# A change to a kernel

A Trainium2 kernel in raw Bass. Each change is traced through the code before it is run; then its result is given, and at the end why.

## The inputs

From the reference program:

~~~python
D_MODEL = 1024
BATCH = 1
SEQ = 256
DEPTH = 1
N_META = 16
S5_GROUP = 16
S5_GROUPS = 32
S5_WIDTH = S5_GROUP * S5_GROUPS
S5_STATE = 64
DT_MIN = 0.001
DT_MAX = 0.1
HG_HEADS = 4
HG_HEAD_DIM = 128
HG_WIDTH = HG_HEADS * HG_HEAD_DIM
CHUNK = 64
N_BRANCH = 2
IN_WIDTH = S5_WIDTH + 4 * HG_WIDTH + N_BRANCH * D_MODEL
IN_SPLITS = (S5_WIDTH, S5_WIDTH + HG_WIDTH, S5_WIDTH + 2 * HG_WIDTH,
             S5_WIDTH + 3 * HG_WIDTH, S5_WIDTH + 4 * HG_WIDTH)
N_EXPERTS = 32
TOP_K = 4
D_EXPERT = D_MODEL
SWIGLU_ALPHA = 1.702
SWIGLU_LIMIT = 7.0
MOE_BLOCK = 256
EPS = 1e-6
kernel_name = "hybrid_s5_hgrn2_moe_meta"
~~~

The reference program's inputs, by name, type and shape:

~~~text
x: float32 [1, 256, 1024]
meta_tokens: float32 [16, 1024]
norm1_gain: float32 [1, 1024]
w_in: float32 [1, 1024, 4608]
s5_lambda_re: float32 [1, 32, 64]
s5_lambda_im: float32 [1, 32, 64]
s5_log_dt: float32 [1, 32]
s5_b_re: float32 [1, 32, 64, 16]
s5_b_im: float32 [1, 32, 64, 16]
s5_c_re: float32 [1, 32, 16, 64]
s5_c_im: float32 [1, 32, 16, 64]
s5_d: float32 [1, 32, 16]
s5_w_glu: float32 [1, 512, 512]
hgrn_lb_logits: float32 [2, 512]
hgrn_norm_gain: float32 [1, 512]
w_branch_s5: float32 [1, 512, 1024]
w_branch_hgrn: float32 [1, 512, 1024]
w_out: float32 [1, 1024, 1024]
norm2_gain: float32 [1, 1024]
w_router: float32 [1, 1024, 32]
b_router: float32 [1, 32]
w_gate_up: float32 [1, 32, 1024, 2048]
b_gate_up: float32 [1, 32, 2048]
w_down: float32 [1, 32, 1024, 1024]
b_down: float32 [1, 32, 1024]
final_norm_gain: float32 [1024]
~~~

## The kernel

This version passes the check below. Parts that the changes do not touch are left out, as marked.

~~~python
from contextlib import ExitStack
import numpy as np
import concourse.bass as bass
from concourse import mybir
F32 = mybir.dt.float32
I32 = mybir.dt.int32
U32 = mybir.dt.uint32
ALU = mybir.AluOpType
ACT = mybir.ActivationFunctionType
AX = mybir.AxisListType.X
P = 128
META, SEQ = 16, 256
# ... lines 13 to 20 left out
TT = SEQ // P
# ... lines 22 to 26 left out
UP, DOWN = 4, 2
PIECES = UP + DOWN
PC = 4096
PLACES = 10
HEAD, ROUND = 2, 5
# ... lines 32 to 69 left out
def build(nc, a, out):
    with ExitStack() as ctx:
# ... lines 72 to 77 left out
        x = sb("x", [P, TT, D])
# ... lines 79 to 87 left out
        ix = sb("ix", [P, TT, 8], U32)
# ... lines 89 to 117 left out
        v_a = at(ringf, L1, TT, W5)
# ... lines 119 to 129 left out
        NT = TOK
        work = [at(ringf, B0 + i * NT, NT) for i in range(17)]
        AHEAD = 3
        waves = [at(w_mix, 6144 + 3 * NT * i, 3, NT) for i in range(AHEAD)]
        turns, rnd = ([at(w_mix, 6144 + NT * (3 * AHEAD + AHEAD * j + i), NT) for i in range(AHEAD)] for j in range(2))
# ... lines 135 to 181 left out
        y_out = at(mixed, 0, TT, D)
# ... lines 183 to 192 left out
        ysl = at(mixed, 5632, 512)
        ctr = at(cst, C_MASK, SEQ)
        ctr_last = at(mixed, D, SEQ)
        pick = at(cst, C_MASK + 256, TT, SLOTS)
        pickw = at(cst, C_MASK + 384, TT, 2, SLOTS)
# ... lines 198 to 201 left out
        ps = [banks[i // 2][:, 512 * (i % 2):512 * (i % 2) + 512] for i in range(8)]
        lg, ex, mask = ([rout[:, 64 * j + 32 * t:64 * j + 32 * t + E] for t in range(TT)] for j in range(3))
        mx = [rout[:, 320 + 8 * t:328 + 8 * t] for t in range(TT)]
        nmx = [rout[:, 336 + t:337 + t] for t in range(TT)]
        den = [rout[:, 338 + t:339 + t] for t in range(TT)]
        ixf = [rout[:, 340 + 4 * t:344 + 4 * t] for t in range(TT)]
# ... lines 208 to 213 left out
        j3 = rout[0:E, 576:576 + 3 * EXTRA]
        half = rout[0:1, 636:638]
        slT = rout[0:E, 640:640 + SEQ]
        wtT = rout[0:E, 896:896 + SEQ]
        islot = at(rout, 1152, TT, ITEMS + 2)
        iwt = at(rout, 1264, TT, ITEMS + 2)
        lgq = at(rout, 896, TT, P)
        slot, wt = ([table[:, t, 0:E] for t in range(TT)] for table in (islot, iwt))
        s = {}
        for n in """consts xload0 xload1 meta rows ident_in gain1_turned gain1_ready s5rows bload cload branch5_w branchh_w out_w expert_rows
                    router_w lastgain win0 win0_rest win1 out_stored
                    ones_set u_moved xs_ready turned_x xnT_ready turned_m
                    rows_turned s5rows_turned s5cols_ready s5r_exp s5r_ang s5r_sin s5r_v
                    bz_ready b_turned b_laid c_turned c_laid
                    proj proj_free bu bu_free ph rounded sines xs5 ysum
                    gelu_in gelu_sig g5_ready glu_mm glu_sig q_sig og_sig logf
                    kq_ready kc_ready og_gated c_ready decay_in decay_out level_in level_mm level_used diag_mm
                    eb_out kh_in kh_exp kh_ready kh_turned khT_ready st_mm st1_ready stot_ready
                    qe_ready o_mm o2_ready ms_mm yh_ready y5_ready gate_sig br_mm mrg_ready wo_mm
                    logit_mm logits_in exped mask_ready
                    rank_mm slot_ready tr_mm cnt_ready start_mm oh_ready item_mm idx_ready
                    rms_out pcol_in xm_ready ohb_used mixed sum_turned sumT_ready wrt_ready inv_ready count_ready og_used first_picks
# ... lines 236 to 242 stand in the diff
        win_d = a["w_in"].rearrange("l (k p) n -> p (l k) n", p=P)
        gu_d = a["w_gate_up"].rearrange("l e (i p u j) n -> p (l e i) u (j n)", i=UP // 2, p=P, u=2)
        gu2_d = a["w_gate_up"].rearrange("l e (i p j) n -> p (l e i) (j n)", i=UP // 2, p=P)
        dn_d = a["w_down"].rearrange("l e (p i q) n -> p (l e) i (q n)", i=DOWN, p=P)
        dn2_d = a["w_down"].rearrange("l e (p q) n -> p (l e) (q n)", p=P)
        GROUPS = [0, 2, 1, 3, 4, 5, 6, 7, 8]
        NG = len(GROUPS)
        V_GROUP = 3
        SUM_PARTS = (NG, 0)
        PROJ = [(n, m) for n in range(NG) for m in range(3 if GROUPS[n] == V_GROUP else 4)]
        PROJ.insert(PROJ.index((V_GROUP + 1, 1)), SUM_PARTS)
        LOOP_TILES = [(3, 1), (2, 1), (2, 1), (1, 2), (2, 1), (2, 1), (2, 1), (2, 0)]
        def load_piece(q, e, r, i=None):
            i, place = r % PIECES if i is None else i, r % PLACES
            if i < UP:
                q.dma_start(home(place).rearrange("p (a n) -> p a n", a=1), gu_d[:, bass.ds(e * (UP // 2) + i // 2, 1), i % 2, :])\
                    .then_inc(landed[place], 16)
            else:
                q.dma_start(home(place).rearrange("p (a n) -> p a n", a=1), dn_d[:, bass.ds(e, 1), i - UP, :])\
                    .then_inc(landed[place], 16)
        def load_half(q, e, r, half, signal):
            i, cols = r % PIECES, slice(PC // 2 * half, PC // 2 * (half + 1))
            src = gu_d[:, e * (UP // 2) + i // 2:e * (UP // 2) + i // 2 + 1, i % 2, cols] if i < UP else dn_d[:, e:e + 1, i - UP, cols]
            q.dma_start(home(r % PLACES)[:, cols].rearrange("p (a n) -> p a n", a=1), src).then_inc(signal, 16)
        def load_pair(q, e, r):
            i, place = r % PIECES, r % PLACES
            src = gu2_d[:, bass.ds(e * (UP // 2) + i // 2, 1), :] if i < UP else dn2_d[:, bass.ds(e, 1), :]
            q.dma_start(home(place, 2).rearrange("p (a n) -> p a n", a=1), src).then_inc(landed[place], 16)
        ALONE = PLACES + ROUND * PIECES
        LAST_ALONE = ALONE - UP - PIECES
        BEFORE_LAST = HEAD + ROUND - 2
        LAST_SLOTS = [(j, i) for j in range(2) for i in range(UP)] + [(j, UP + i) for j in range(2) for i in range(DOWN)]
        def slot_of(m, i, last):
            if last and m >= BEFORE_LAST:
# ... lines 277 to 294 stand in the diff
        block = ctx.enter_context(nc.Block())
        @block.sync
        def _(sp):
            for t in range(TT):
                sp.dma_start(x[:, t, :], x_d[:, t, :]).then_inc(s["xload%d" % t], 16)
            for n in range(NG):
                if n >= 2:
                    sp.wait_ge(s["proj"], 1 + max(q for q, tile in enumerate(PROJ) if tile[0] == n - 2))
                g = GROUPS[n]
                if n == 0:
                    sp.dma_start(win[0][:, :, 0:256], win_d[:, :, g * 512:g * 512 + 256]).then_inc(s["win0"], 16)
                    sp.dma_start(win[0][:, :, 256:512], win_d[:, :, g * 512 + 256:(g + 1) * 512]).then_inc(s["win0_rest"], 16)
                    sp.dma_start(cst[:, P:C_ALL], a["shape_consts"][:, P:C_ALL]).then_inc(s["consts"], 16)
                else:
                    sp.dma_start(win[n % 2], win_d[:, :, g * 512:(g + 1) * 512]).then_inc(s["win%d" % (n % 2)], 16)
                if n == 0:
                    sp.dma_start(bre, a["s5_b_re"].rearrange("l (i g) p h -> (g p) (l i) h", g=2)).then_inc(s["bload"], 16)
                    sp.dma_start(bim, a["s5_b_im"].rearrange("l (i g) p h -> (g p) (l i) h", g=2)).then_inc(s["bload"], 16)
                    sp.dma_start(cn[:, 0], a["s5_c_re"].rearrange("l (t g) h p -> (g h) (l t) p", t=4)).then_inc(s["cload"], 16)
                    sp.dma_start(cn[:, 1], a["s5_c_im"].rearrange("l (t g) h p -> (g h) (l t) p", t=4)).then_inc(s["cload"], 16)
                if n == 2:
                    sp.dma_start(w_glu, a["s5_w_glu"].rearrange("l (k p) n -> p (l k) n", p=P)).then_inc(s["branch5_w"], 16)
# ... lines 317 to 329 left out
            sp.dma_start(w_lo, w_out_d[:, :, 0:D // 2]).then_inc(s["out_w"], 16)
            for b in range(2):
                sp.dma_start(w_hi[:, b], w_out_d[:, :, D // 2 + D // 4 * b:D // 2 + D // 4 * (b + 1)]).then_inc(s["out_w"], 16)
            sp.wait_ge(s["o_mm"], 1)
            for r in (0, 1, 2):
                load_piece(sp, 0, r)
            sp.wait_ge(s["og_used"], 1)
            load_piece(sp, 1, 7)
            sp.wait_ge(s["yh_ready"], 2)
            sp.dma_start(wrt, a["w_router"].rearrange("l (k p) n -> p (l k) n", p=P)).then_inc(s["router_w"], 16)
            sp.dma_start(brt, a["b_router"].to_broadcast([P, E])).then_inc(s["router_w"], 16)
            sp.wait_ge(s["br_mm"], 8)
            for r in (3, 4):
                load_piece(sp, 0, r)
            sp.wait_ge(s["br_mm"], 16)
            load_piece(sp, 0, 5)
            sp.wait_ge(s["mrg_ready"], 4)
            sp.dma_start(parked.rearrange("p (a n) -> p a n", a=1), gu_d[:, 5:6, 0, 0:PC // 2]).then_inc(s["parked_in"], 16)
            sp.wait_ge(s["ysl_ready"], 1)
            for h in range(2):
                sp.dma_start(ysl[SLOTS * h:SLOTS * h + E, :],
                             a["b_down"].rearrange("l e n -> (l e) n")[:, 512 * h:512 * h + 512]).then_inc(s["down_bias"], 16)
# ... lines 352 to 367 stand in the diff
                load_piece(sp, r // PIECES, r)
            sp.wait_ge(s["idx_ready"], 1)
            rounds = sp.value_load(idx[0:1, ITEMS + 2:ITEMS + 3], min_val=(E - HEAD) // ROUND, max_val=(ITEMS - HEAD) // ROUND)
            def load_last_two(q):
                for n, (j, i) in enumerate(LAST_SLOTS):
                    r = BEFORE_LAST * PIECES + n
                    if i in (0, UP):
                        e = sp.value_load(idx[0:1, bass.ds(q * ROUND + BEFORE_LAST + j, 1)], min_val=0, max_val=E - 1)
                    sp.wait_ge(s["piece_used"], q * (ROUND * PIECES) + (r - PLACES + 1))
                    if n + 1 < len(LAST_SLOTS):
                        load_piece(sp, e, r, i)
                        continue
                    for half, landing_of in ((0, landed[r % PLACES]), (1, s["last_half"])):
                        cols = slice(PC // 2 * half, PC // 2 * (half + 1))
                        sp.dma_start(home(r % PLACES)[:, cols].rearrange("p (a n) -> p a n", a=1), dn_d[:, bass.ds(e, 1), i - UP, cols])\
                            .then_inc(landing_of, 16)
            def load_more(q, lo, hi, last=False):
                e = None
                for r in range(lo, hi):
                    if e is None or r % PIECES == 0:
                        e = sp.value_load(idx[0:1, bass.ds(q * ROUND + r // PIECES, 1)], min_val=0, max_val=E - 1)
                    if not in_pair(r) or (last and r >= LAST_ALONE):
                        sp.wait_ge(s["piece_used"], q * (ROUND * PIECES) + (r - PLACES + 1))
                        load_piece(sp, e, r)
                    elif r % 2 == 0:
                        sp.wait_ge(s["piece_used"], q * (ROUND * PIECES) + (r - PLACES + 2))
                        load_pair(sp, e, r)
            last_round = sp.value_load(idx[0:1, ITEMS + 3:ITEMS + 4], min_val=(E - HEAD) // ROUND - 1, max_val=(ITEMS - HEAD) // ROUND - 1)
            with sp.Fori(1, last_round) as q:
                load_more(q, PLACES, ALONE)
            load_more(last_round, PLACES, BEFORE_LAST * PIECES, True)
            load_last_two(last_round)
            sp.wait_ge(s["piece_used"], rounds * (ROUND * PIECES) + (HEAD * PIECES - PLACES + 1))
            sp.dma_start(fgain, a["final_norm_gain"].rearrange("(o n) -> o n", o=1).to_broadcast([P, D])).then_inc(s["lastgain"], 16)
            for t in range(TT):
# ... lines 403 to 406 left out
            sp.wait_ge(s["out_stored"], 16 * 2 * TT)
# ... lines 408 to 424 left out
        def _(act):
            n_ach = [0]
            def link(ins):
                n_ach[0] += 1
                ins.then_inc(s["ach"], 1)
                act.wait_ge(s["ach"], n_ach[0])
            def f(o, i, fn, **k):
                return nc.scalar.activation(o, i, fn, **k)
# ... lines 433 to 437 left out
            def mean_root(v, n, bias=None):
                return f(v, v, ACT.Sqrt, scale=1.0 / D, bias=zero_c[0:n, 2:3] if bias is None else bias)
            nc.scalar.preload_act_table(ACT.Sqrt)
            act.wait_ge(s["var_in"], 1)
            mean_root(small[:, 4:5], P).then_inc(s["root_out"], 1)
            act.wait_ge(s["xload1"], 16)
            link(f(xsq[1], x[:, 1, :], ACT.Square, accum_out=small[:, 5:6]))
            mean_root(small[:, 5:6], P).then_inc(s["root_out"], 1)
            act.wait_ge(s["meta"], 16)
            link(f(xmn, xm[:, :], ACT.Square, accum_out=small[0:META, 8:9]))
            mean_root(small[0:META, 8:9], META).then_inc(s["root_out"], 1)
# ... lines 449 to 461 left out
            def turns_of(i):
# ... lines 463 to 465 left out
                link(f(turns[n], steps, ACT.Identity, scale=s5c[:, 1, i:i + 1]))
                f(rnd[n], turns[n], ACT.Identity, bias=zero_c[:, 3:4]).then_inc(s["ph"], 1)
            def sines_of(i):
                act.wait_ge(s["rounded"], i + 1)
                if i >= AHEAD:
                    act.wait_ge(s["wave_free"], i - AHEAD + 1)
# ... lines 472 to 480 left out
            def proj_copy(dst, rows=P):
# ... lines 482 to 484 left out
                if dst.free_size() == TOK:
                    f(dst[:, 0:META], ps[n % 2][:, SEQ:TOK], ACT.Copy)
                    f(dst[:, META:TOK], ps[n % 2][:, 0:SEQ], ACT.Copy).then_inc(s["proj_free"], 1)
                    return
                f(dst, ps[n % 2][0:rows, 0:dst.free_size()], ACT.Copy).then_inc(s["proj_free"], 1)
# ... lines 490 to 514 left out
            for i in range(ST):
                before, after = LOOP_TILES[i // 2]
                if i == ST - 2:
                    act.wait_ge(s["acol"], 1)
# ... lines 519 to 533 left out
                if i == 0:
                    act.wait_ge(s["c_turned"], 1)
                    for c in range(2):
                        last = f(blk[:, 2 + c, :, :], ps[6 + c][:, :].rearrange("p (a n) -> p a n", a=4), ACT.Copy)
# ... lines 538 to 582 left out
            def lay_sum(n, t, lo, hi, bank):
                act.wait_ge(s["sum_turned"], n)
                f(sumT[:, lo:hi, t * P:(t + 1) * P], ps[bank][:, 0:(hi - lo) * P].rearrange("p (a n) -> p a n", a=hi - lo), ACT.Copy)\
                    .then_inc(s["sumT_ready"], 1)
            def lay_parts(n, t):
                act.wait_ge(s["logit_parts"], n)
                f(lgq[:, t, :], ps[(1, 5)[t]][:, P:2 * P], ACT.Copy).then_inc(s["logit_laid"], 1)
            lay_sum(1, 0, 0, 4, 4)
            lay_sum(2, 1, 0, 4, 5)
            act.wait_ge(s["var_in"], 2)
            mean_root(small[:, 32:33], P).then_inc(s["root_out"], 1)
            lay_sum(3, 0, 4, 8, 6)
            lay_parts(1, 1)
            lay_parts(2, 0)
            lay_sum(4, 1, 4, 6, 7)
            lay_sum(5, 1, 6, 8, 4)
            act.wait_ge(s["var_in"], 3)
            mean_root(small[:, 33:34], P, small[:, 36:37]).then_inc(s["root_out"], 1)
            act.wait_ge(s["logits_in"], TT)
            for t in range(TT):
                f(ex[t], lg[t], ACT.Exp, bias=nmx[t]).then_inc(s["exped"], 1)
            nc.scalar.preload_act_table(ACT.Sigmoid)
            def lay_gathered(w, bank):
                act.wait_ge(s["gathered"], w + 1)
                f(xgS, ps[bank][:, :], ACT.Copy).then_inc(s["xgs_ready"], 1)
            lay_gathered(0, 6)
            def combine_parts(w, bank=0, dst=ctr):
                act.wait_ge(s["ct_mm"], w + 1)
                f(dst, ps[bank][:, 0:SEQ], ACT.Copy).then_inc(s["ct_ready"], 1)
            combine_parts(0, 3)
            def one_item(w):
                act.wait_ge(s["gate_in"], w + 1)
                f(sgm, gt, ACT.Sigmoid, scale=1.702).then_inc(s["gate_sg"], 1)
                lay_gathered(w + 1, 2)
# ... lines 617 to 629 stand in the diff
            lay_gathered(last_item, 2)
            combine_parts(last_item)
            act.wait_ge(s["gate_in"], n_items)
            f(sgm, gt, ACT.Sigmoid, scale=1.702).then_inc(s["gate_sg"], 1)
            nc.scalar.preload_act_table(ACT.Sqrt)
            combine_parts(n_items, dst=ctr_last)
# ... lines 636 to 642 stand in the diff
                f(small[:, 40 + t:41 + t], small[:, 40 + t:41 + t], ACT.Sqrt, scale=1.0 / D, bias=zero_c[:, 2:3])\
                    .then_inc(s["root_out"], 1)
        @block.tensor
        def _(pe):
            def mm(o, l, r, start, stop):
                return nc.tensor.matmul(o, l, r, start=start, stop=stop, skip_group_check=True)
            def tr(o, i, n=P):
                return nc.tensor.transpose(o, i, ident[0:n, 0:n])
            def keep_warm(n, bank=2):
                for _ in range(n):
                    mm(ps[bank][:, 0:P], ones[:, :], ones[:, :], True, True)
            pe.wait_ge(s["ones_set"], 1)
            keep_warm(14, 7)
            pe.wait_ge(s["ident_in"], 32)
            tr(ps[6][:, 0:8], grow1[:, :], 8).then_inc(s["gain1_turned"], 1)
            for t in range(TT):
                pe.wait_ge(s["xs_ready"], t + 1)
                for k in range(KD):
                    last = tr(ps[2 * t + k // 4][:, (k % 4) * P:(k % 4 + 1) * P], xs[t][:, k * P:(k + 1) * P])
                last.then_inc(s["turned_x"], 1)
                keep_warm(3 - t, 7)
            n_proj = [0]
            def proj_tile(n, m):
                q = n_proj[0]
                n_proj[0] += 1
                if (n, m) == SUM_PARTS:
                    pe.wait_ge(s["proj_free"], PROJ.index((V_GROUP, 2)) + 1)
# ... lines 670 to 718 left out
            pe.wait_ge(s["x0_ready"], 1)
# ... lines 720 to 781 left out
            def level(n):
# ... lines 783 to 786 left out
                for j in range(8):
                    col = qk[:, j * P:(j + 1) * P]
                    if n == 0:
                        last = mm(ps[2][0:64, j * 64:(j + 1) * 64], col[:, 0:64], col[:, 64:P], j == 0, j == 7)
                        continue
                    if n == 1:
                        for b in (0, 64):
                            last = mm(ps[3][b:b + 32, j * 32:(j + 1) * 32], col[:, b:b + 32], col[:, b + 32:b + 64], j == 0, j == 7)
                        continue
# ... lines 796 to 833 left out
            for h in range(HEADS):
                for c in range(TT):
# ... lines 836 to 880 left out
            def logit_groups(t, lo, hi, ready):
# ... lines 882 to 885 left out
                last.then_inc(s["logit_parts"], 1)
            def add_groups(n, t, stop):
                pe.wait_ge(s["logit_laid"], n)
# ... lines 889 to 895 left out
            def gather_part(t):
                for h in range(2):
                    last = mm(ps[6][SLOTS * h:SLOTS * (h + 1), :], pick[:, t, :], x[:, t, 512 * h:512 * h + 512],
                              t == 0, t == TT - 1)
# ... lines 900 to 915 left out
            turn_sum(4, 1, 4, 6, 7)
            add_groups(2, 1, False)
            pe.wait_ge(s["mask_ready"], 1)
            mm(ps[1][:, 64:64 + E], tri, mask[0], True, True).then_inc(s["rank_mm"], 1)
            turn_sum(5, 1, 6, 8, 4)
            logits(1, 4, 6, 4)
            logits(1, 6, 8, 5).then_inc(s["logit_mm"], 1)
            pe.wait_ge(s["first_picks"], 1)
            gather_part(0)
            keep_warm(2)
            pe.wait_ge(s["mask_ready"], 2)
            mm(ps[5][:, 64:64 + E], tri, mask[1], True, False)
            mm(ps[5][:, 64:64 + E], ones[:, :], mask[0], False, True).then_inc(s["rank_mm"], 1)
            for t in range(TT):
                last = mm(ps[3][0:E, 0:1], mask[t], ones[:, 0:1], t == 0, t == TT - 1)
            last.then_inc(s["rank_mm"], 1)
            keep_warm(1)
            pe.wait_ge(s["pick_ready"], 1)
            gather_part(1).then_inc(s["gathered"], 1)
            pe.wait_ge(s["expert_rows"], 64)
            pe.wait_ge(s["ohb_ready"], 1)
# ... lines 937 to 943 stand in the diff
                pe.wait_ge(s["slot_ready"], 1)
                pe.wait_ge(s["count_ready"], 1)
                for t in range(TT):
                    tr(ps[2][0:E, t * P:(t + 1) * P], slot[t])
                    last = tr(ps[2][0:E, (2 + t) * P:(3 + t) * P], wt[t])
# ... lines 949 to 955 stand in the diff
                    mm(o[:, 0:EXTRA], slT[:, t * P:(t + 1) * P], further, True, False)
                    mm(o[:, 0:EXTRA], neg, ohc, False, True)
                    mm(o[:, 64:64 + EXTRA], wtT[:, t * P:(t + 1) * P], further, True, True)
                mm(ps[2][0:1, 2 * P:2 * P + EXTRA], cst[0:E, C_PI:C_PI + 1], further, True, True).then_inc(s["item_mm"], 1)
            def gather(w, bank):
                pe.wait_ge(s["pick_ready"], w + 1)
                pe.wait_ge(s["ysl_ready"], w)
                for t in range(TT):
                    for h in range(2):
                        last = mm(ps[bank][SLOTS * h:SLOTS * (h + 1), :], pick[:, t, :], x[:, t, 512 * h:512 * h + 512],
                                  t == 0, t == TT - 1)
                last.then_inc(s["gathered"], 1)
            def turn_gathered(w, bank):
                pe.wait_ge(s["xgs_ready"], w + 1)
                for j in range(4):
                    last = tr(ps[bank][:, j * P:(j + 1) * P], xgS.rearrange("p (c j) -> p j c", j=4)[:, j, :])
                last.then_inc(s["xg_turned"], 1)
            def turn_last(w1, bank=0):
                pe.wait_ge(s["w_pickw"], w1)
                for t in range(TT):
                    last = tr(ps[bank][:, t * P:(t + 1) * P], pickw[:, t, :, :].rearrange("p a b -> p (a b)"))
                last.then_inc(s["ct_mm"], 1)
            def add_last(w, first=False, weights=ctr):
                pe.wait_ge(s["ct_ready"], w + 1)
                pe.wait_ge(s["ysl_ready"], w + 1)
                for t, sm in ((0, "comb0"), (1, "comb1")):
                    for b in range(2):
                        hs = slice(SLOTS * b, SLOTS * (b + 1))
                        last = mm(ps[(6, 4)[t] + b][:, :], weights[hs, t * P:(t + 1) * P], ysl[hs, :], first, True)
                    last.then_inc(s[sm], 1)
            turn_gathered(0, 7)
            add_bias(1).then_inc(s["ohb_used"], 1)
            def add_tokens(t, b):
# ... lines 989 to 996 stand in the diff
                return home(r % PLACES)
            def gate_up(m, w, q=None, last=False):
                pe.wait_ge(s["xg_ready"], w + 1)
                if m > 0:
                    pe.wait_ge(s["ohb_ready"], w + 1)
                    pe.wait_ge(s["ct_ready"], w + 1)
                    add_bias(0)
                    add_bias(1).then_inc(s["ohb_used"], 1)
                for i in range(UP):
                    piece = landed_piece(m, i, q, last).rearrange("p (j b c h x) -> p j b h c x", j=2, b=2, h=2, x=8)
                    for j in range(2):
                        weights = piece[:, j]
                        if q is None and j == 0 and m * PIECES + i == PARKED:
                            pe.wait_ge(s["parked_in"], 16)
                            weights = parked.rearrange("p (b c h x) -> p b h c x", b=2, h=2, x=8)
                        for b in range(2):
# ... lines 1013 to 1030 stand in the diff
                for c in range(4):
                    end = tr(ps[3][:, c * P:(c + 1) * P], up.rearrange("p (c q) -> p q c", q=4)[:, c, :])
                end.then_inc(s["h_turned"], 1)
            def down(m, w, q=None, last=False, pieces=range(DOWN)):
                pe.wait_ge(s["hT_ready"], w + 1)
                for i in pieces:
                    piece = landed_piece(m, UP + i, q, last)
                    for c in range(4):
                        if last and m > BEFORE_LAST and i == DOWN - 1 and c == 2:
                            pe.wait_ge(s["last_half"], 16)
# ... lines 1041 to 1060 stand in the diff
                gate_up(BEFORE_LAST, w0, q, True)
                gather(w1, 2)
                add_last(w0)
                turn_h(w0)
                turn_gathered(w1, 1)
                turn_last(pe.snap(w0 + 2))
                gate_up(BEFORE_LAST + 1, w1, q, True)
                down(BEFORE_LAST, w0, q, True, range(1))
                turn_h(w1)
                turn_last(pe.snap(w1 + 2))
                down(BEFORE_LAST, w0, q, True, range(1, DOWN))
                add_last(w1)
                down(BEFORE_LAST + 1, w1, q, True)
            for m in range(HEAD + ROUND):
                item(m)
            pe.wait_ge(s["count_ready"], 1)
            n_rounds = pe.value_load(idx[0:1, ITEMS + 2:ITEMS + 3], min_val=(E - HEAD) // ROUND, max_val=(ITEMS - HEAD) // ROUND)
            last_round = pe.value_load(idx[0:1, ITEMS + 3:ITEMS + 4], min_val=(E - HEAD) // ROUND - 1, max_val=(ITEMS - HEAD) // ROUND - 1)
            with pe.Fori(1, last_round) as q:
                for m in range(HEAD, HEAD + ROUND):
                    item(m, q)
# ... lines 1082 to 1087 stand in the diff
            n_dch = [0]
            V = nc.vector
            def link(ins):
                n_dch[0] += 1
                ins.then_inc(s["dch"], 1)
                dve.wait_ge(s["dch"], n_dch[0])
            def tt(o, i0, i1, op):
                return V.tensor_tensor(out=o, in0=i0, in1=i1, op=op)
            def ts(o, i, s1, s2, op0, op1=None):
                return V.tensor_scalar(o, i, s1, s2, op0, op1) if op1 is not None else V.tensor_scalar(o, i, s1, None, op0)
            def stt(o, i0, sc, i1, op0, op1):
                return V.scalar_tensor_tensor(out=o, in0=i0, scalar=sc, in1=i1, op0=op0, op1=op1)
            def wide(col, n):
                return col.unsqueeze(2).to_broadcast([col.shape[0], col.shape[1], n])
            MU, AD, SU = ALU.mult, ALU.add, ALU.subtract
            V.memset(zero_c[:, 0:1], 0.0)
            V.memset(zero_c[:, 2:3], EPS)
            V.memset(zero_c[:, 3:4], MAGIC)
            link(V.memset(zero_c[:, 1:2], float(np.float32(np.pi / 2))))
            def scaled(n, v, inv, dst, src):
                dve.wait_ge(s["root_out"], n)
                link(V.reciprocal(inv, v))
# ... lines 1110 to 1115 left out
            V.tensor_tensor_reduce(xsq[0], x[:, 0, :], x[:, 0, :], 1.0, 0.0, MU, AD, small[:, 4:5]).then_inc(s["var_in"], 1)
# ... lines 1117 to 1122 left out
            lay_turned(0, 1).then_inc(s["x0_ready"], 1)
# ... lines 1124 to 1166 left out
            def mark(ins):
                n_dch[0] += 1
                ins.then_inc(s["dch"], 1)
                return n_dch[0]
            def after(n):
                dve.wait_ge(s["dch"], n)
            def fraction(i):
                dve.wait_ge(s["ph"], i + 1)
                stt(rnd[i % AHEAD], rnd[i % AHEAD], MAGIC, turns[i % AHEAD], SU, SU).then_inc(s["rounded"], 1)
# ... lines 1176 to 1193 left out
            tt(small[:, 16:20], pcol[:, 20:24], pcol[:, 16:20], SU).then_inc(s["acol"], 1)
# ... lines 1195 to 1210 left out
            for i in range(ST):
# ... lines 1212 to 1222 left out
                tt(back[1], twice(zim[:, z]), cos_less[i % AHEAD][:, :, z], MU).then_inc(s["wave_free"], 1)
# ... lines 1224 to 1231 left out
                dve.wait_ge(s["wave_free"], i + 1)
# ... lines 1233 to 1369 left out
            V.memset(ysl, 0.0).then_inc(s["ysl_ready"], 1)
# ... lines 1371 to 1384 left out
            expert_of(0).then_inc(s["ohb_ready"], 1)
# ... lines 1386 to 1390 left out
            def inverse(t):
                dve.wait_ge(s["root_out"], 4 + t)
# ... lines 1393 to 1418 left out
            squares_of(0, 0, D, 32).then_inc(s["var_in"], 1)
# ... lines 1420 to 1427 left out
            squares_of(1, 768, D, 33).then_inc(s["var_in"], 1)
# ... lines 1429 to 1442 left out
            both = range(TT)
# ... lines 1444 to 1451 left out
            dve.wait_ge(s["exped"], TT)
# ... lines 1453 to 1464 left out
            for t in range(TT):
                last = V.tensor_copy(pickw[:, t, :, 0:E], wt[t].unsqueeze(1).to_broadcast([P, 2, E]))
            last.then_inc(s["w_pickw"], 1)
            def weights_of(w):
                dve.wait_ge(s["ct_mm"], w + 1)
                for t in range(TT):
                    for h in range(2):
                        last = ts(pickw[:, t, h, :], iota_s, islot[:, t, bass.ds(w, 1)], iwt[:, t, bass.ds(w, 1)],
                                  ALU.is_equal, MU)
                last.then_inc(s["w_pickw"], 1)
            def one_item(w, more=True):
                if more:
                    picks(w + 1).then_inc(s["pick_ready"], 1)
                dve.wait_ge(s["piece_used"], w * PIECES + (UP if more else UP - DOWN))
                pair = [ps[b][:, :].rearrange("p (f g) -> p g f", g=2) for b in range(2)]
                for b in range(2):
                    last = ts(gt[:, 256 * b:256 * (b + 1)], pair[b][:, 0, :], LIMIT, None, ALU.min)
                last.then_inc(s["gate_in"], 1)
                for b in range(2):
                    last = ts(up[:, 256 * b:256 * (b + 1)], pair[b][:, 1, :], LIMIT, -LIMIT, ALU.min, ALU.max)
                last.then_inc(s["w_gate"], 1)
                dve.wait_ge(s["w_gate"], w + 1)
                stt(up, up, 1.0, gt, AD, MU).then_inc(s["w_up"], 1)
# ... lines 1488 to 1506 stand in the diff
            link(ts(half[:, 0:1], half[:, 0:1], MAGIC, None, AD))
            link(ts(half[:, 0:1], half[:, 0:1], MAGIC, None, SU))
            ts(idx[0:1, ITEMS + 2:ITEMS + 3], half[:, 0:1], float((E - HEAD) // ROUND), None, AD)
            ts(idx[0:1, ITEMS + 3:ITEMS + 4], half[:, 0:1], float((E - HEAD) // ROUND - 1), None, AD)
            ts(idx[0:1, ITEMS + 1:ITEMS + 2], half[:, 0:1], float(ROUND), float(E - 1), MU, AD)
            ts(idx[0:1, ITEMS + 4:ITEMS + 5], half[:, 0:1], float(ROUND), float(E - 2), MU, AD)
            ts(idx[0:1, ITEMS:ITEMS + 1], half[:, 0:1], float(ROUND), float(E), MU, AD).then_inc(s["count_ready"], 1)
            js, ja, jb = (j3[:, EXTRA * k:EXTRA * (k + 1)] for k in range(3))
            link(ts(js, iota_e[0:E, 0:EXTRA], first, None, SU))
            ts(ja, js, 0.0, None, ALU.is_ge)
            link(ts(jb, js, cx, None, ALU.is_lt))
            link(tt(oh[:, E:ITEMS], ja, jb, MU))
            for g in range(1, 4):
                V.tensor_copy(oh_up[g - 1][:, E:ITEMS], oh[:, E:ITEMS])
            link(ts(js, js, 1.0, None, AD))
            tt(ohc, js, oh[:, E:ITEMS], MU)
# ... lines 1523 to 1529 stand in the diff
                V.tensor_copy(islot[:, t, E:ITEMS], ps[2][:, P * t:P * t + EXTRA])
                last = V.tensor_copy(iwt[:, t, E:ITEMS], ps[2][:, P * t + 64:P * t + 64 + EXTRA])
            link(last)
# ... lines 1533 to 1541 stand in the diff
                link(V.reciprocal(small[:, 42 + t:43 + t], small[:, 40 + t:41 + t]))
                for b in range(2):
                    hs = slice(512 * b, 512 * b + 512)
                    stt(y_out[:, t, hs], ps[(6, 4)[t] + b], small[:, 42 + t:43 + t], fgain[:, hs], MU, MU).then_inc(s["w_last"], 1)
_INS = ["x", "meta_tokens", "norm1_gain", "w_in", "s5_lambda_re", "s5_lambda_im", "s5_log_dt", "s5_b_re",
        "s5_b_im", "s5_c_re", "s5_c_im", "s5_d", "s5_w_glu", "hgrn_lb_logits", "hgrn_norm_gain", "w_branch_s5",
        "w_branch_hgrn", "w_out", "norm2_gain", "w_router", "b_router", "w_gate_up", "b_gate_up", "w_down",
        "b_down", "final_norm_gain"]
def kernel(**inputs):
    import concourse.bacc as bacc
    from concourse.bass_utils import run_bass_kernel_spmd
    nc = bacc.Bacc("TRN2", target_bir_lowering=False, num_devices=1)
    arrays = {n: np.ascontiguousarray(inputs[n]) for n in _INS}
    arrays["shape_consts"] = shape_constants()
    feeds, views = {}, {}
    for n, v in arrays.items():
        feeds[f"in_{n}"] = v
        views[n] = nc.dram_tensor(f"in_{n}", v.shape, mybir.dt.from_np(v.dtype), kind="ExternalInput").ap()
    out = nc.dram_tensor("out_0", (1, SEQ, D), F32, kind="ExternalOutput").ap()
    build(nc, views, out)
    r = run_bass_kernel_spmd(nc, [feeds], core_ids=[0])
    return r.results[0]["out_0"]
~~~

## The check

Each version is built for the chip and then run in the instruction-level simulator with its race detector on. The run must end, and the outputs must be finite and agree with the reference within bounds. A version can fail by a data race, a semaphore race, a deadlock, NaN or inf, wrong values, a read of memory that it has not written, or a refusal by the build. The simulator fills memory that was never written with NaN and refuses most reads of bytes that still belong to an earlier tile.

## Change 1, to the kernel above

~~~diff
--- before.py
+++ after.py
@@ -236,7 +236,7 @@
                     pick_ready gathered xg_ready gate_in gate_sg h_done
                     ct_mm ct_ready ysl_ready comb0 comb1 piece_used w_last xgs_ready xg_turned
                     down_bias
-                    acol dch ach w_gate w_up ohb_ready h_turned hT_ready w_pickw var_in root_out last_half wave_free x0_ready parked_in nine_half ten_half half_used logit_parts logit_laid""".split():
+                    acol dch ach w_gate w_up ohb_ready h_turned hT_ready w_pickw var_in root_out last_half wave_free x0_ready parked_in half_used logit_parts logit_laid ysl_rest""".split():
             s[n] = sem(n)
         landed = [sem(f"landed{i}") for i in range(PLACES)]
         x_d = a["x"].rearrange("b (t p) d -> p (b t) d", p=P)
@@ -277,18 +277,19 @@
                 return BEFORE_LAST * PIECES + LAST_SLOTS.index((m - BEFORE_LAST, i))
             return m * PIECES + i
         PARKED = 2 * PIECES + 2
-        IN_HALVES = {9: "nine_half", 10: "ten_half"}
+        IN_HALVES = (9, 10, 15, 16)
         def in_pair(r):
             return r % (ROUND * PIECES) // 2 != PLACES // 2
         def landing(r, q, last):
-            turns = 16 * (r // PLACES + 1)
+            halved = 16 * sum(h % PLACES == r % PLACES and (q is not None or h <= r) for h in IN_HALVES)
+            turns = 16 * (r // PLACES + 1) + halved
             if q is None:
                 return turns
             if r % 2 == 0:
                 return q * (16 * ROUND * PIECES // PLACES) + turns
             if in_pair(r) and not (last and r >= LAST_ALONE):
                 return None
-            once_more = 16 * (ALONE // PLACES) + 16
+            once_more = 16 * (ALONE // PLACES) + 16 + halved
             if r % PLACES != 1:
                 return once_more
             return q * 16 + once_more + (16 if last and r > LAST_ALONE + PLACES else 0)
@@ -352,16 +353,18 @@
             sp.wait_ge(s["wo_mm"], 2)
             load_piece(sp, 1, 8)
             sp.wait_ge(s["wo_mm"], 4)
-            load_half(sp, 1, 9, 0, s["nine_half"])
+            load_half(sp, 1, 9, 0, landed[9])
             sp.wait_ge(s["wo_mm"], 5)
             load_half(sp, 1, 9, 1, landed[9])
             load_piece(sp, 1, 6)
-            sp.wait_ge(s["half_used"], 1)
-            load_half(sp, 1, PLACES, 0, s["ten_half"])
-            sp.wait_ge(s["piece_used"], 1)
-            load_half(sp, 1, PLACES, 1, landed[0])
-            for r in range(PLACES + 1, PLACES + ROUND * PIECES):
+            for r in range(PLACES, PLACES + ROUND * PIECES):
+                if r in IN_HALVES:
+                    sp.wait_ge(s["half_used"], IN_HALVES.index(r))
+                    load_half(sp, r // PIECES, r, 0, landed[r % PLACES])
                 sp.wait_ge(s["piece_used"], r - PLACES + 1)
+                if r in IN_HALVES:
+                    load_half(sp, r // PIECES, r, 1, landed[r % PLACES])
+                    continue
                 if r == PARKED:
                     load_half(sp, 2, r, 1, landed[r % PLACES])
                     continue
@@ -617,13 +620,13 @@
                 combine_parts(w + 1)
                 act.wait_ge(s["piece_used"], (w + 1) * PIECES)
                 f(ysl, ps[2][:, :], ACT.Copy).then_inc(s["ysl_ready"], 1)
-            one_item(0)
-            one_item(1)
+            for w in range(4):
+                one_item(w)
             act.wait_ge(s["count_ready"], 1)
             n_items = act.value_load(idx[0:1, ITEMS:ITEMS + 1], min_val=E, max_val=ITEMS)
             last_item = act.value_load(idx[0:1, ITEMS + 1:ITEMS + 2], min_val=E - 1, max_val=ITEMS - 1)
             before_last = act.value_load(idx[0:1, ITEMS + 4:ITEMS + 5], min_val=E - 2, max_val=ITEMS - 2)
-            with act.Fori(2, before_last) as w:
+            with act.Fori(4, before_last) as w:
                 one_item(w)
             act.wait_ge(s["gate_in"], last_item)
             f(sgm, gt, ACT.Sigmoid, scale=1.702).then_inc(s["gate_sg"], 1)
@@ -636,7 +639,7 @@
             act.wait_ge(s["piece_used"], last_item * PIECES + UP)
             f(ysl, ps[2][:, :], ACT.Copy).then_inc(s["ysl_ready"], 1)
             act.wait_ge(s["piece_used"], n_items * PIECES)
-            f(ysl, ps[2][:, :], ACT.Copy).then_inc(s["ysl_ready"], 1)
+            f(ysl[:, 0:256], ps[2][:, 0:256], ACT.Copy).then_inc(s["ysl_ready"], 1)
             for t in range(TT):
                 act.wait_ge(s[("comb0", "comb1")[t]], n_items + 1)
                 link(f(squares, banks[3 - t][:, :], ACT.Square, accum_out=small[:, 40 + t:41 + t]))
@@ -937,7 +940,7 @@
             add_bias(0)
             def first_of_further():
                 pe.wait_ge(s["cnt_ready"], 1)
-                pe.wait_ge(s["ysl_ready"], 2)
+                pe.wait_ge(s["ysl_ready"], 4)
                 mm(ps[2][0:E, 0:1], tri[0:E, 0:E], cx, True, True)
                 mm(ps[2][0:1, 1:2], ones[0:E, 0:1], cx, True, True).then_inc(s["start_mm"], 1)
             def slots_in_rows():
@@ -949,7 +952,7 @@
                 last.then_inc(s["tr_mm"], 1)
             def further_items():
                 pe.wait_ge(s["oh_ready"], 1)
-                pe.wait_ge(s["ysl_ready"], 3)
+                pe.wait_ge(s["ysl_ready"], 5)
                 further = oh[:, E:ITEMS]
                 for t in range(TT):
                     o = ps[2][:, P * t:P * (t + 1)]
@@ -989,8 +992,6 @@
                 mm(ps[(6, 4)[t] + b][:, :], ident, x[:, t, 512 * b:512 * b + 512], False, True)
             def landed_piece(m, i, q, last):
                 r = slot_of(m, i, last)
-                if q is None and r in IN_HALVES:
-                    pe.wait_ge(s[IN_HALVES[r]], 16)
                 count = landing(r, q, last)
                 if count is not None:
                     pe.wait_ge(landed[r % PLACES], count)
@@ -1013,18 +1014,16 @@
                             for h in range(2):
                                 end = mm(ps[b][SLOTS * h:SLOTS * (h + 1), :], xgT[:, i % 2, j, i // 2, :], weights[:, b, h, :, :],
                                          False, i == UP - 1 and j == 1)
-                        if m == 0 and i == 0 and j == 0:
+                        if q is None and j == 0 and m * PIECES + i + PLACES in IN_HALVES:
                             end.then_inc(s["half_used"], 1)
                     end.then_inc(s["piece_used"], 1)
-                    if q is None and i == 1 and m >= HEAD + ROUND - 4:
-                        add_tokens((m - 3) // 2, (m - 3) % 2)
-                    if m == 0 and i == 0:
-                        turn_last(1, 3)
-                    if m == 1 and i == 0:
+                    if last and i == 1 and m < HEAD + 2 * TT:
+                        add_tokens((m - HEAD) // 2, (m - HEAD) % 2)
+                    if q is None and m == 3 and i == 0:
                         first_of_further()
-                    if m == 1 and i == 2:
+                    if q is None and m == 3 and i == 2:
                         slots_in_rows()
-                    if q is None and m == 2 and i == 0:
+                    if q is None and m == 4 and i == 0:
                         further_items()
             def turn_h(w):
                 pe.wait_ge(s["h_done"], w + 1)
@@ -1041,20 +1040,22 @@
                         for h in range(2):
                             end = mm(ps[2][SLOTS * h:SLOTS * (h + 1), :], hT[:, c, i, :],
                                      piece[:, c * D + 512 * h:c * D + 512 * h + 512], i == 0 and c == 0, i == DOWN - 1 and c == 3)
+                        if q is None and c == 1 and m * PIECES + UP + i + PLACES in IN_HALVES:
+                            end.then_inc(s["half_used"], 1)
                     end.then_inc(s["piece_used"], 1)
             def item(m, q=None, last=False):
                 w = m if q is None else pe.snap(q * ROUND + m)
                 on = (lambda v: v) if q is None else pe.snap
                 gate_up(m, w, q, last)
                 gather(on(w + 1), 2)
+                if m == 0:
+                    turn_last(1, 3)
+                    pe.wait_ge(s["down_bias"], 32)
+                add_last(w, m == 0)
                 turn_h(w)
                 turn_gathered(on(w + 1), 1)
-                down(m, w, q, last, range(1))
-                if m == 0:
-                    pe.wait_ge(s["down_bias"], 32)
-                add_last(w, m == 0)
                 turn_last(on(w + 2))
-                down(m, w, q, last, range(1, DOWN))
+                down(m, w, q, last)
             def last_two(q):
                 w0 = pe.snap(q * ROUND + BEFORE_LAST)
                 w1 = pe.snap(q * ROUND + BEFORE_LAST + 1)
@@ -1082,6 +1083,7 @@
             for m in range(HEAD, BEFORE_LAST):
                 item(m, last_round, True)
             last_two(last_round)
+            pe.wait_ge(s["ysl_rest"], 1)
             add_last(n_rounds * ROUND + HEAD, weights=ctr_last)
         @block.vector
         def _(dve):
@@ -1488,19 +1490,18 @@
                 dve.wait_ge(s["w_up"], w + 1)
                 dve.wait_ge(s["gate_sg"], w + 1)
                 tt(up, up, sgm, MU).then_inc(s["h_done"], 1)
-                if not more:
-                    weights_of(w)
+                weights_of(w)
                 dve.wait_ge(s["h_turned"], w + 1)
                 if not more:
                     dve.wait_ge(s["piece_used"], w * PIECES + UP)
                 V.tensor_copy(hT, ps[3][:, :].rearrange("p (a b c) -> p a b c", a=4, b=2)).then_inc(s["hT_ready"], 1)
                 if more:
-                    weights_of(w)
                     take_gathered(w + 1, 1)
                 if more:
                     dve.wait_ge(s["ohb_used"], w + 1)
                     expert_of(w + 1).then_inc(s["ohb_ready"], 1)
-            one_item(0)
+            for w in range(3):
+                one_item(w)
             dve.wait_ge(s["start_mm"], 1)
             V.tensor_copy(first, ps[2][0:E, 0:1])
             link(ts(half[:, 0:1], ps[2][0:1, 1:2], 1.0 / ROUND, 0.4, MU, AD))
@@ -1523,7 +1524,7 @@
             dve.wait_ge(s["tr_mm"], 1)
             V.tensor_copy(slT, ps[2][0:E, 0:SEQ])
             V.tensor_copy(wtT, ps[2][0:E, SEQ:2 * SEQ]).then_inc(s["oh_ready"], 1)
-            one_item(1)
+            one_item(3)
             dve.wait_ge(s["item_mm"], 1)
             V.tensor_copy(idx[0:1, E:ITEMS], ps[2][0:1, 2 * P:2 * P + EXTRA]).then_inc(s["idx_ready"], 1)
             for t in range(TT):
@@ -1533,9 +1534,12 @@
             dve.wait_ge(s["idx_ready"], 1)
             n_items = dve.value_load(idx[0:1, ITEMS:ITEMS + 1], min_val=E, max_val=ITEMS)
             last_item = dve.value_load(idx[0:1, ITEMS + 1:ITEMS + 2], min_val=E - 1, max_val=ITEMS - 1)
-            with dve.Fori(2, last_item) as w:
+            with dve.Fori(4, last_item) as w:
                 one_item(w)
             one_item(last_item, False)
+            dve.wait_ge(s["comb1"], n_items)
+            dve.wait_ge(s["piece_used"], n_items * PIECES)
+            V.tensor_copy(ysl[:, 256:512], ps[2][:, 256:512]).then_inc(s["ysl_rest"], 1)
             dve.wait_ge(s["lastgain"], 16)
             for t in range(TT):
                 dve.wait_ge(s["root_out"], 6 + t)
~~~

### Trace

1. Hunks in order.
- Semaphores: `nine_half`, `ten_half` go, `ysl_rest` comes.
- `IN_HALVES = (9, 10, 15, 16)`; `landing` adds `halved` to the `landed[]` counts.
- SP: both halves of r = 9, 10, 15, 16 increment `landed[r % PLACES]`; waits on `half_used`.
- ACT: four unrolled items, `Fori(4, ...)`; the last `ysl` copy covers `[:, 0:256]` of `ps[2]`.
- PE: `ysl_ready` waits 4 and 5; the `IN_HALVES` wait goes; `half_used` increments in `gate_up` and `down`; `add_tokens` moves to the last round; routing work moves to m = 3, 4; `item` is reordered; wait on `ysl_rest`.
- DVE: `weights_of(w)` earlier; items 0 to 3 unrolled; new copy `ps[2][:, 256:512]` to `ysl[:, 256:512]`.

2. Do the `landed` counts for q None match? Places 9, 0, 5, 6 are halved. r=9: 16 + 16 = 32, two halves. r=10: place 0 got 16 from r=0 plus two halves = 48; `turns` = 32 + 16 = 48. r=15: 16 + 32 = 48; formula 32 + 16. r=16 likewise 48. r=5 and r=6: h <= r fails, 16. r=19: 32 + 16 = 48; r=25, 26: 48 + 16 = 64; r=39: 64 + 16 = 80. All agree with the loads.

3. Can a smaller wait be met by a later half? The wait `landed[5] >= 16` (r=5) precedes the matmuls that raise `half_used` to 2, and SP issues half 0 of r=15 only after `half_used >= 2`. The same holds for `landed[0] >= 16` (index 1) and `landed[6] >= 16` (index 3). With both halves on one semaphore, 48 needs every increment. For q not None, `halved` is a constant 16 on those places, in `turns` and `once_more` alike: q=1, r=16 (global 46, place 6): 48 + 32 + 16 = 96 = five fills of 16 plus one extra half. Closed.

4. `half_used` increments: `gate_up` m=0, i=0, j=0 (r+10 = 10) gives 1; `down` m=0, i=1, c=1 (4+1+10 = 15) gives 2; `gate_up` m=1, i=0, j=0 (16) gives 3. SP waits `IN_HALVES.index(r)` = 1, 2, 3. In `down`, c = 0, 1 read columns 0 to 2047 = `PC // 2`, which is the half refilled. Matmuls complete in program order (the Trainium skill, "PSUM — Partial Sum Buffer"), so the increment on `end` covers them.

5. Reordered `item`. Item 0: `turn_last(1, 3)` needs `w_pickw >= 1` (initial copy), gives `ct_mm` 1; ACT `combine_parts(0, 3)` gives `ct_ready` 1; `add_last(0)` waits it, so `turn_h(0)` writes `ps[3]` after ACT has read it. DVE `weights_of(0)` waits `ct_mm >= 1`, available before `turn_h(0)`, so no cycle with `h_turned`. `turn_last(w + 2)` overwrites `ps[0]`; `w_pickw` follows DVE's reads of `ps[0]` through the `w_gate` wait. `combine_parts(w + 1)` overwrites `ctr` after `ct_mm >= w + 2`, issued behind `add_last(w)`. `down(w)` writes `ps[2]` after `turn_gathered` waited `xgs_ready >= w + 2`. Each order has a line.

6. Routing work in `ps[2]`. `first_of_further` at m=3 waits `ysl_ready >= 4`: memset 1, items 0 to 2 give 2, 3, 4. DVE after `one_item(2)` waits `start_mm`; PE's `gate_up(3)` needs `xg_ready` 4 and `ohb_ready` 4, both inside `one_item(2)`. `further_items` at m=4 waits `ysl_ready >= 5`, from ACT item 3, which needs `piece_used >= 24`. `gather(w + 1, 2)` waits `pick_ready >= w + 2`, which DVE raises in `one_item(3)` and `one_item(4)` after its reads of `ps[2]`. ACT's `value_load` follows `count_ready`. The pattern is the old one shifted by two items, with no cycle. SP's `idx_ready` arrives during item 4, while its static loads up to r=39 need `piece_used >= 30`.

7. `add_tokens`: `last`, m = 2, 3, 4 in `item(m, last_round, True)`, m=5 in `last_two`; (t, b) = (0,0), (0,1), (1,0), (1,1). All four, with `start=False` onto banks 4 to 7 that `add_last(0, True)` opened. Bank 7 was last read before `xg_ready` 1, awaited in `gate_up(0)`. The sum is unchanged apart from order.

8. The new DVE copy, write side. `ysl` readers: `add_last(w1)` with w1 = n_items − 1 raises `comb1` to n_items (calls w = 0 to n_items − 1). `dve.wait_ge(s["comb1"], n_items)` covers it. That call waited `ysl_ready >= n_items`, ACT's full copy, so the earlier write is ordered too. The final `add_last` waits `ysl_rest >= 1` and `ysl_ready >= n_items + 1`. The two writes are disjoint columns of `ysl`. Operand: one fp32 PSUM input, SBUF output, legal on VectorE.

9. The new DVE copy, read side. `ps[2] = banks[1][:, 0:512]` is one bank of 512 fp32. ACT:
`act.wait_ge(s["piece_used"], n_items * PIECES)` then `f(ysl[:, 0:256], ps[2][:, 0:256], ACT.Copy)`.
DVE: `dve.wait_ge(s["piece_used"], n_items * PIECES)` then `V.tensor_copy(ysl[:, 256:512], ps[2][:, 256:512])`.
With n_items = 32 both wait for 192, raised by the last matmul of `down(BEFORE_LAST + 1, ...)`. `comb1 >= 32` was reached earlier, by `add_last(w1)`. Does anything order the two reads? DVE does not wait `ysl_ready >= n_items + 1`; ACT does not wait `ysl_rest`. DVE's later `root_out` wait comes after the copy. Both engines are idle and are released by the same increment. Both read all 128 partitions, so all four quadrants of bank 2 are shared. The Trainium skill, "PSUM — Partial Sum Buffer", states that a ScalarE read with a VectorE read on one bank and quadrant raises `PSUM_COLLISION`, also at disjoint columns, and returns wrong data. Disjoint columns therefore do not close this. It is an unordered same-bank pair of two engines.

10. Neighbours: ACT's next instruction waits `comb0 >= n_items + 1`, behind PE's `ysl_rest` wait, and reads banks 6, 7; DVE's next waits `lastgain`. Neither adds an order between the two copies. The bodies of `picks`, `take_gathered` and `add_bias` are left out and nothing here rests on them.

11. Weighing. The counts of steps 2 to 4 agree, the reordering of steps 5 to 7 closes, and the SBUF side of step 8 is ordered. The one open fault is step 9: ACT and DVE read bank `ps[2]` with no order on every schedule, at the tail of the run. The forecast is a data race, as a PSUM bank conflict between those two copies; a pass would need the detector to tolerate that read pair.

Verdict before the run: it fails with a data race (chance of passing: 30 in 100).

### Result

The version failed with a data race.

~~~text
PsumBankConflict: PSUM bank conflict (core 0): Activation READ(ps2) and the earlier DVE READ(ps2) both use PSUM bank 2, partitions 0-31, and nothing orders them: the earlier instruction is DVE instruction #874 and engine Activation is only synchronized with DVE instructions through #873.
Prior Instruction I-4810 : DVE TensorCopy wait:S[piece_used]>=R[DVE_tmp_4807] out=[dt.float32@mixed_set+5888:[[14336, 128], [1, 256]]] in=[dt.float32@ps2_set+256:[[1024, 128], [1, 256]]]  update:S[ysl_rest]++1
Current Instruction I-1300 : ACT Activation wait:S[piece_used]>=R[Activation_tmp_1297] out=[dt.float32@mixed_set+5632:[[14336, 128], [1, 256]]] in=[dt.float32@ps2_set:[[1024, 128], [1, 256]], 0, 1, 0] func=ActivationFunctionType.Copy  update:S[ysl_ready]++1
~~~

## Trying a fix

Step 9 found it: DVE #874 (I-4810, `ysl_rest`) and the ACT copy I-1300 read `ps2` unordered, and ACT knows DVE only through #873. The engines need disjoint quadrants of bank 2; splitting by partitions supplies that and, unlike a wait, lets both copies run together.

~~~diff
--- before.py
+++ after.py
@@ -640,5 +640,5 @@
             f(ysl, ps[2][:, :], ACT.Copy).then_inc(s["ysl_ready"], 1)
             act.wait_ge(s["piece_used"], n_items * PIECES)
-            f(ysl[:, 0:256], ps[2][:, 0:256], ACT.Copy).then_inc(s["ysl_ready"], 1)
+            f(ysl[0:SLOTS, :], ps[2][0:SLOTS, :], ACT.Copy).then_inc(s["ysl_ready"], 1)
             for t in range(TT):
                 act.wait_ge(s[("comb0", "comb1")[t]], n_items + 1)
@@ -1540,5 +1540,5 @@
             dve.wait_ge(s["comb1"], n_items)
             dve.wait_ge(s["piece_used"], n_items * PIECES)
-            V.tensor_copy(ysl[:, 256:512], ps[2][:, 256:512]).then_inc(s["ysl_rest"], 1)
+            V.tensor_copy(ysl[SLOTS:2 * SLOTS, :], ps[2][SLOTS:2 * SLOTS, :]).then_inc(s["ysl_rest"], 1)
             dve.wait_ge(s["lastgain"], 16)
             for t in range(TT):
~~~

With `SLOTS` at 64, which the `pick` and `pickw` offsets imply, ACT reads quadrants 0 and 1 and DVE quadrants 2 and 3, so no bank and quadrant is shared. The halves still fill `ysl`, and no semaphore count changes. The risk is a detector that compares whole banks, or a hidden fault in the final `add_last`; the message's "partitions 0-31" speaks for quadrants. A pass is likely. Chance of passing: 90 in 100.

The patched version passed the check.

The run confirms that copies on disjoint quadrants need no order between them in the check; the patched version was not run on a chip. The patch cures the fault with no added wait. It gives up the split by columns: each copy spans 512 columns of half the partitions. `SLOTS` = 64 was inferred from offsets, its own line being left out. A DVE wait for `ysl_ready >= n_items + 1` would also order the two copies, giving up the overlap; it was not run.

## Why change 1 failed

The rule that decides the case is that two engines on one PSUM bank and quadrant need an order, reads and disjoint columns included. It comes from the Trainium skill, "PSUM — Partial Sum Buffer". Before the change `f(ysl, ps[2][:, :], ACT.Copy)` was the only evacuation after the last `down`, so no second engine read the bank there.

On a chip that page gives `PSUM_COLLISION`, status 1004 and mostly wrong read data when such reads overlap (not run here).

The trace in hindsight. Step 9 decided it.

Step 6's "shifted by two items" holds for `first_of_further` and `slots_in_rows` (m 1 to 3), `further_items` (2 to 4), DVE's routing work and ACT's `count_ready` wait (after two items, now after four), and the waits 4 and 5 are right. Step 6's claim that `pick_ready` follows DVE's `ps[2]` reads rested partly on left-out lines, as did step 7's claim about bank 7. Taken over the whole trace, step 10's claim that nothing rests on the left-out bodies is false: step 6 places `xg_ready` 4 inside `one_item(2)`, whose printed lines raise `xg_ready` nowhere, so a left-out body must raise it.

The first result settles step 11's doubt: the detector does not tolerate the read pair on shared quadrants. The patched version keeps the changes of steps 2 to 7 and passed with them together; no run tested one of them alone. No second fault showed.

To carry over. When a PSUM evacuation is split between ScalarE and VectorE, check whether both parts lie in one bank and quadrant, as a split by columns within a bank does. If so, one copy must be ordered after the other's completion, directly or through another engine, or the parts must lie in different quadrants or banks; a shared wait on the producing matmul does not order them.
